# A change to a kernel

A Trainium2 kernel in raw Bass. Each change is traced through the code before it is run; then its result is given, and at the end why.

## The inputs

From the reference program:

~~~python
D_MODEL = 2048
BATCH = 1
SEQ = 512
DEPTH = 1
DEC_BATCH = 8
DEC_SEQ = 1
PAST_LEN = 4096
PAGE_SIZE = 128
A_HEADS = 8
A_KV_HEADS = 2
A_HEAD_DIM = 128
A_WIDTH = A_HEADS * A_HEAD_DIM
IDX_HEADS = 16
IDX_DIM = 64
TOPK_MAX = 256
Q_BLOCK = 128
B_HEADS = 8
B_KDIM = 128
B_VDIM = 128
B_WIDTH = B_HEADS * B_VDIM
CONV_W = 4
CONV_DIM = 2 * B_HEADS * B_KDIM + B_WIDTH
GDN_CHUNK = 64
NORM_EPS = 1e-6
_SPLIT_SIZES = (A_WIDTH, A_KV_HEADS * A_HEAD_DIM, A_KV_HEADS * A_HEAD_DIM, IDX_HEADS * IDX_DIM, IDX_DIM, IDX_HEADS, A_WIDTH,
                CONV_DIM, B_HEADS, B_HEADS, B_WIDTH, D_MODEL, D_MODEL)
N_IN = sum(_SPLIT_SIZES)
kernel_name = 'dsa_gdn_parallel_hybrid_step'
_drawn_inputs = setup_inputs
def setup_inputs(seed: int = 0) -> dict:
    key = jax.random.key(seed)
    ks = jax.random.split(key, 24)
    f32 = jnp.float32
    n_pages = PAST_LEN // PAGE_SIZE
    n_used = DEC_BATCH * n_pages
    n_pool = n_used + max(1, n_used // 4)
    def nrm(k, shape, s=1.0):
        return jax.random.normal(k, shape, f32) * s
    x_prompt = nrm(ks[0], (BATCH, SEQ, D_MODEL))
    x_sample = nrm(ks[1], (DEC_BATCH, DEC_SEQ, D_MODEL))
    cache_k = nrm(ks[2], (DEPTH, n_pool, PAGE_SIZE, A_KV_HEADS, A_HEAD_DIM))
    cache_v = nrm(ks[3], (DEPTH, n_pool, PAGE_SIZE, A_KV_HEADS, A_HEAD_DIM))
    cache_kidx = nrm(ks[4], (DEPTH, n_pool, PAGE_SIZE, IDX_DIM))
    state_conv = nrm(ks[5], (DEPTH, DEC_BATCH, CONV_W - 1, CONV_DIM))
    state_ssm = nrm(ks[6], (DEPTH, DEC_BATCH, B_HEADS, B_KDIM, B_VDIM), 0.05)
    page_table = jax.random.permutation(ks[7], n_pool)[:n_used].reshape(DEC_BATCH, n_pages).astype(jnp.int32)
    pre_norm = 1.0 + nrm(ks[8], (DEPTH, D_MODEL), 0.02)
    post_norm = 1.0 + nrm(ks[9], (DEPTH, D_MODEL), 0.02)
    w_in = nrm(ks[10], (DEPTH, D_MODEL, N_IN), D_MODEL ** -0.5)
    idx_k_norm = 1.0 + nrm(ks[11], (DEPTH, IDX_DIM), 0.02)
    conv_w = nrm(ks[12], (DEPTH, CONV_W, CONV_DIM), CONV_W ** -0.5)
    a_log = jnp.log(jax.random.uniform(ks[13], (DEPTH, B_HEADS), f32, 1.0, 16.0))
    dt = jnp.exp(jax.random.uniform(ks[14], (DEPTH, B_HEADS), f32, math.log(1e-3), math.log(1e-1)))
    dt_bias = dt + jnp.log(-jnp.expm1(-dt))
    gdn_norm = 1.0 + nrm(ks[15], (DEPTH, B_VDIM), 0.02)
    w_pa = nrm(ks[16], (DEPTH, A_WIDTH, D_MODEL), A_WIDTH ** -0.5)
    w_pb = nrm(ks[17], (DEPTH, B_WIDTH, D_MODEL), B_WIDTH ** -0.5)
    w_o = nrm(ks[18], (DEPTH, D_MODEL, D_MODEL), D_MODEL ** -0.5)
    return {'x_prompt': x_prompt, 'x_sample': x_sample, 'cache_k': cache_k, 'cache_v': cache_v,
            'cache_kidx': cache_kidx, 'state_conv': state_conv, 'state_ssm': state_ssm, 'page_table': page_table,
            'pre_norm': pre_norm, 'post_norm': post_norm, 'w_in': w_in, 'idx_k_norm': idx_k_norm, 'conv_w': conv_w,
            'a_log': a_log, 'dt_bias': dt_bias, 'gdn_norm': gdn_norm, 'w_pa': w_pa, 'w_pb': w_pb, 'w_o': w_o}
def setup_inputs(seed=0):
    import zlib
    import numpy as np
    out = dict(_drawn_inputs(seed))
    spreads = {}
    factors = {}
    for name, (base, spread) in spreads.items():
        noise = np.random.default_rng([zlib.crc32(name.encode()), seed]).standard_normal(out[name].shape)
        drawn = base * np.exp(spread * noise) if base else spread * noise
        out[name] = __import__('jax').numpy.asarray(drawn.astype(out[name].dtype))
    for name, factor in factors.items():
        out[name] = (out[name] * factor).astype(out[name].dtype)
    return out
~~~

## The kernel

This version passes the check below. Parts that the changes do not touch are left out, as marked.

~~~python
from contextlib import ExitStack
import concourse.bass as bass
from concourse import mybir
ALU = mybir.AluOpType
ACT = mybir.ActivationFunctionType
F32 = mybir.dt.float32
BF16 = mybir.dt.bfloat16
F16 = mybir.dt.float16
I32 = mybir.dt.int32
U32 = mybir.dt.uint32
AX = mybir.AxisListType.X
P = 128
D = 2048
KT = D // P
NP = 512
NS = 8
T = NP + NS
HALF = T // 2
TT = NP // P
TOK = [P] * TT + [NS]
HD = 128
AH, AKV = 8, 2
GRP = AH // AKV
IH, ID = 16, 64
BH = 8
CONV = 4
CD = 3 * BH * HD
# ... lines 28 to 38 left out
C_ZA = 2640
C_AB = 6736
C_ZB = 6752
C_GA = 7776
# ... lines 43 to 50 stand in the diff
def tok(t):
    return slice(t * P, t * P + TOK[t])
def build(nc, x_prompt, x_sample, cache_k, cache_v, cache_kidx, state_conv, state_ssm, page_table, pre_norm,
          post_norm, w_in, idx_k_norm, conv_w, a_log, dt_bias, gdn_norm, w_pa, w_pb, w_o,
          y_p, y_s, k_p, v_p, kidx_p, conv_p, ssm_p, k_s, v_s, kidx_s, conv_s, ssm_s):
    with ExitStack() as ctx:
        def sb(name, shape, dt=F32):
            return ctx.enter_context(nc.sbuf_tensor(name, shape, dt))
        def sem(name):
            return ctx.enter_context(nc.semaphore(name))
        hT = sb("hT", [P, KT, 2, T], F16)
        raw = sb("raw", [P, 2, KT, P])
        wsp = sb("wsp", [P, 2, 2, KT, P], F16)
        UA = sb("UA", [P, 20, T])
        UB = sb("UB", [P, 32, T])
        idx = sb("idx", [P, TT, NP])
        UAf = UA[:, :, :].rearrange("p a b -> p (a b)")
        UBf = UB[:, :, :].rearrange("p a b -> p (a b)")
        idf = idx[:, :, :].rearrange("p a b -> p (a b)")
        hTf = hT[:, :, :, :].rearrange("p a s b -> p (a s b)").bitcast(F32)
        UA16 = UAf[:, 0:8 * T].bitcast(F16).rearrange("p (k s n) -> p k s n", k=8, s=2)
        UBq16 = UBf[:, U_BQ * T:(U_BQ + 8) * T].bitcast(F16).rearrange("p (k s n) -> p k s n", k=8, s=2)
        mT16 = UBf[:, 16 * T:32 * T].bitcast(F16).rearrange("p (k s n) -> p k s n", k=16, s=2)
# ... lines 74 to 83 left out
        kIT = sb("kIT", [P, T])
# ... lines 85 to 99 left out
        qm = sb("qm", [P, 1088])
# ... lines 101 to 134 left out
        par = UBf[:, 16256:16384]
        QS = UAf[:, U_QI * T:U_QI * T + 8 * T]
# ... lines 137 to 144 left out
        QS = UAf[:, U_QI * T:U_QI * T + 8 * T]
# ... lines 146 to 149 left out
        Ls = idf[0:64, 0:257]
        PTs_s = idf[:, 512:640].rearrange("p (h c) -> p h c", h=2)
        tmpS = idf[:, 640:704]
        kd = idf[:, 0:512].rearrange("p (c n) -> p c n", c=4)
        vb = idf[:, 512:1024].rearrange("p (c n) -> p c n", c=4)
        Ds = idf[:, 1024:1536].rearrange("p (c n) -> p c n", c=4)
        atT = idf[:, 1536:2048].rearrange("p (c n) -> p c n", c=4)
        R2 = UAf[:, U_K * T:U_K * T + 4 * T]
        Mb = [R2[:, 512 * i:512 * i + 512].rearrange("p (c n) -> p c n", c=4) for i in range(4)]
        Yt = qm[:, 0:512].rearrange("p (c n) -> p c n", c=4)
        outn = qm[:, 512:1024].rearrange("p (c n) -> p c n", c=4)
# ... lines 161 to 163 left out
        rr = vnf[:, 640:768]
        vnew = vnf[:, 768:896]
# ... lines 166 to 179 stand in the diff
        Yo = UAf[:, 0:5 * D].rearrange("p (t d) -> p t d", t=5)
        xf = UBf[:, 0:4 * D].rearrange("p (t d) -> p t d", t=4)
# ... lines 182 to 184 left out
        pj = [ctx.enter_context(nc.psum_tensor(f"pj{i}", [P, 2, 512], F32)) for i in range(2)]
# ... lines 186 to 191 left out
        w_hi, w_lo, x_tmp, x_hi = sem("w_hi"), sem("w_lo"), sem("x_tmp"), sem("x_hi")
# ... lines 193 to 196 left out
        proj_done, proj_evac, y_evac = sem("proj_done"), sem("proj_evac"), sem("y_evac")
# ... lines 198 to 224 left out
        waited = sem("waited")
        gate_out = [sem("gate_out0"), sem("gate_out1")]
        gate_in = [sem("gate_in0"), sem("gate_in1")]
        gate_sig = sem("gate_sig")
        mrg, g_nt_in = sem("mrg"), sem("g_nt_in")
        z_silu, gated = sem("z_silu"), sem("gated")
# ... lines 231 to 240 left out
        w_in_v = w_in[0].rearrange("(k p) n -> p k n", p=P)
        pa_v = w_pa[0].rearrange("(k p) n -> p k n", p=P)
        pb_v = w_pb[0].rearrange("(k p) n -> p k n", p=P)
        o_v = w_o[0].rearrange("(k p) n -> p k n", p=P)
        kidx_rows = cache_kidx[0].rearrange("g (q s) d -> (g q) (s d)", s=2)
# ... lines 246 to 251 stand in the diff
        @block.sync
        def _(sp):
            sp.dma_start(par[0:16, :], pre_norm[0].rearrange("(k p) -> k p", p=P)).then_inc(par_in, 16)
            sp.dma_start(par[16:112, :], conv_w[0].rearrange("j (c p) -> (j c) p", p=P)).then_inc(par_in, 16)
            sp.dma_start(par[112:113, :], gdn_norm[0:1, :]).then_inc(par_in, 16)
            for t in range(TT):
                sp.dma_start(x_nat[:, t, :], x_prompt[0, tok(t), :]).then_inc(x_in[t], 16)
            sp.dma_start(x_nat[0:NS, TT, :], x_sample.rearrange("b s d -> (b s) d")).then_inc(x_in[TT], 16)
            sp.dma_start(wa[:, :, 0:80], w_in_v[:, :, C_KI:C_KI + 80]).then_inc(wa_in, 16)
            sp.dma_start(wa[:, :, 80:96], w_in_v[:, :, C_AB:C_AB + 16], ).then_inc(wa_in, 16)
            sp.dma_start(st_nat, state_conv[0].rearrange("b j c -> (b j) c")).then_inc(st_in, 16)
            sp.dma_start(conv_s[0, :, 0:2, :], state_conv[0, :, 1:3, :]).then_inc(cv_out, 16)
            def load(slot, src, dst=None):
                sp.dma_start(raw[:, slot, :, :] if dst is None else dst, src).then_inc(w_in_s[slot], 16)
            def split_free(v):
                sp.wait_ge(w_lo, v)
                sp.sem_inc(waited, 1)
            def in_loads(i, base, col, first=0):
                for u in range(first, 4):
                    split_free(4 * i + (base + u - 1))
                    load(u % 2, w_in_v[:, :, bass.ds(col + P * u + 4 * P * i, P)])
            for u in range(2):
                load(u, w_in_v[:, :, C_Q + P * u:C_Q + P * u + P])
# ... lines 275 to 308 stand in the diff
                    load(u % 2, o_v[:, :, bass.ds(P * u + 4 * P * i, P)])
            sp.wait_ge(y_evac, 32)
            sp.wait_ge(proj_done, G_F)
            for t in range(TT):
                sp.dma_start(xf[:, t, :], x_prompt[0, tok(t), :]).then_inc(x_back, 16)
            sp.dma_start(xfs[0:NS, :], x_sample.rearrange("b s d -> (b s) d")).then_inc(x_back, 16)
            sp.dma_start(postb, post_norm[0:1, :].broadcast_to([P, D])).then_inc(x_back, 16)
            for t in range(5):
                sp.wait_ge(y_fin, t + 1)
                sp.dma_start(y_p[0, tok(t), :] if t < TT else y_s.rearrange("b s d -> (b s) d"),
                             Yo[0:TOK[t], t, :]).then_inc(y_out, 16)
            sp.wait_ge(y_out, 16 * 5)
        @block.gpsimd
        def _(pool):
# ... lines 323 to 353 left out
            g.memset(qm[:, :], 0.0).then_inc(consts, 1)
# ... lines 355 to 411 left out
            for q in range(16):
                if q >= 2:
                    pool.wait_ge(s_op, q - 1)
                g.tensor_tensor(vexp[q % 2], gsm[0:64, 0:2, :].rearrange("p a b -> p (a b)").unsqueeze(1).broadcast_to([64, 4, P]),
                                ident[0:64, 4 * q:4 * q + 4].unsqueeze(2).broadcast_to([64, 4, P]), ALU.mult).then_inc(s_vx, 1)
        @block.tensor
        def _(pe):
# ... lines 419 to 440 left out
            for t in range(5):
                n = TOK[t]
                for k in range(KT):
                    for e, (xs, ws) in enumerate(((0, 0), (0, 1), (1, 0))):
                        m = te.matmul(mb[0][0:n, 96 * t:96 * t + 96], hT[:, k, xs, tok(t)], wa16[:, ws, k, :],
                                      start=(k == 0 and e == 0), stop=(k == KT - 1 and e == 2))
# ... lines 447 to 453 left out
            def project_step(pair, slot, rhs, k, k0=0, kn=KT):
                for ws, xs in ((0, 0), (0, 1), (1, 0)):
                    for half in range(2):
                        m = te.matmul(pj[pair][:, half, 0:HALF], wsp[:, slot, ws, k0 + k, :],
                                      rhs[:, k, xs, half * HALF:half * HALF + HALF],
                                      start=(k == 0 and ws + xs == 0), stop=(k == kn - 1 and ws == 1))
                if k == kn - 1:
                    m.then_inc(proj_done, 1)
            def project(pair, slot, rhs, k0=0, kn=KT):
                for k in range(kn):
                    project_step(pair, slot, rhs, k, k0, kn)
            gate_step = [0]
            def gate_part(n):
                for x in range(n):
# ... lines 468 to 475 stand in the diff
                    pe.wait_ge(w_lo, 4 * i + (u + 1))
                    if not (first and u < 2):
                        pe.wait_ge(proj_evac, 4 * i + (u - 1))
                    project(u % 2, u % 2, hT)
            tiles_b(0, True)
            with pe.Fori(1, 5) as i:
                tiles_b(i, False)
            pe.wait_ge(proj_evac, 20)
# ... lines 484 to 491 left out
            te.matmul(mb[2][:, 0:64], swap[:, :], UA[:, U_QI:U_QI + 8, NP:T], start=True, stop=True).then_inc(q_swap, 1)
# ... lines 493 to 496 left out
            for n in range(48):
# ... lines 498 to 500 left out
                lo = 64 * (hh % 2)
                te.matmul(mb[n % 4][:, 0:P * (t + 1)], UA[lo:lo + 64, U_QI + hh // 2, tok(t)],
                          kIT[lo:lo + 64, 0:P * (t + 1)], start=True, stop=True).then_inc(idx_ps, 1)
            pe.wait_ge(idx_relu, 48)
            def kidx_T(b):
                pe.wait_ge(kraw_in[b % 2], 256 * (b // 2 + 1))
                for q in range(4):
                    if b:
                        pe.wait_ge(kp_sb, 4 * (b - 1) + q + 1)
# ... lines 510 to 515 stand in the diff
                    pe.wait_ge(ks_sum, b - 1)
                for c in range(16):
                    m = te.matmul(pj[0][:, b % 2, 32 * c:32 * c + 32], kTp[b % 2][:, c, :], qblk[:, b, :],
# ... lines 519 to 521 left out
            for b in range(NS):
# ... lines 523 to 528 stand in the diff
            m.then_inc(ks_ps, 1)
# ... lines 530 to 532 left out
                te.matmul(mb[0][:, 0:NS], ones[:, :], srt[:, 0, :], start=True, stop=True).then_inc(cnt_all, 1)
# ... lines 534 to 540 stand in the diff
            srt_pair = t1[:, 0:NS * 17]
# ... lines 542 to 551 left out
            for b in range(NS):
# ... lines 553 to 564 left out
                                  coef[:, :], start=True, stop=True)
# ... lines 566 to 572 stand in the diff
                    pe.wait_ge(lg_max, n - 1)
# ... lines 574 to 582 left out
            def probs_v(n):
# ... lines 584 to 588 left out
                for l in range(t + 1):
                    m = te.matmul(pj[0][:, n % 2, 0:P], vn[:, l, c0:c0 + HD], PTs[:, n % 2, l * P:l * P + P],
                                  start=(l == 0), stop=(l == t))
                m.then_inc(pv_ps, 1)
            NI = AH * TT
# ... lines 594 to 604 stand in the diff
                    pe.wait_ge(sk_sb, b - 1)
# ... lines 606 to 611 left out
                for n in range(AKV):
                    m = te.matmul(pj[1][0:64, 0, 0:257], qm[:, (2 * b + n) * 64:(2 * b + n) * 64 + 64], KTs[:, n, :],
# ... lines 614 to 631 left out
            for q in range(6):
                if q >= 2:
                    pe.wait_ge(cv_sb, q - 1)
                for u in range(4):
                    m = te.transpose(mb[q % 2][0:11, u * P:u * P + P], UB[:, U_BQ + 4 * q + u, NP - 3:T], ident[:, :])
# ... lines 637 to 643 stand in the diff
            def head_sums(n):
# ... lines 645 to 647 left out
                for half in range(2):
                    m = te.matmul(pj[n % 2][:, half, 0:HALF], ones[:, :], nrm[n % 4][:, half * HALF:half * HALF + HALF],
# ... lines 650 to 658 left out
            for h in range(BH):
                for c in range(TT):
                    m = te.matmul(mb[2][:, c * P:c * P + P], gv[:, 0, c * BH + h:c * BH + h + 1].broadcast_to([P, P]),
                                  tri_le[:, :], start=True, stop=True)
                m.then_inc(g_row, 1)
                for c in range(TT):
# ... lines 665 to 668 left out
                    m = te.matmul(pj[0][:, 0, c * P:c * P + P], UB[:, U_BQ + h, tok(c)], UB[:, U_BK + h, tok(c)],
                                  start=True, stop=True)
                m.then_inc(g_pre_ps, 1)
                gate_part(5)
# ... lines 673 to 704 left out
                for c in range(TT):
# ... lines 706 to 721 left out
                    gate_part(1)
# ... lines 723 to 726 left out
                gate_part(2)
# ... lines 728 to 751 left out
            pe.wait_ge(gated, 16)
# ... lines 753 to 768 stand in the diff
            pe.wait_ge(y_evac, 32)
            def out_T(i, j, first):
                pe.wait_ge(proj_evac, 4 * i + (93 + j))
                if not (first and j < 2):
# ... lines 773 to 775 left out
                te.transpose(mb[2 + j % 2][0:NS, 0:P], oT[j % 2][:, NP:T], ident[:, :]).then_inc(oT_ps, 1)
            def out_tiles(i, first):
                for u in range(4):
                    pe.wait_ge(w_lo, 4 * i + (L_F + u + 1))
                    if not (first and u < 2):
                        pe.wait_ge(proj_evac, 4 * i + (92 + u - 1))
                    project(u % 2, u % 2, mT16)
                    if not (first and u == 0):
                        if u:
                            out_T(i, u - 1, first)
# ... lines 786 to 788 left out
            with pe.Fori(1, 4) as i:
# ... lines 790 to 792 left out
        def _(act):
# ... lines 794 to 796 left out
            act.dma_start(alog, a_log[0:1, :].broadcast_to([P, BH])).then_inc(row_in, 16)
            act.dma_start(dtb, dt_bias[0:1, :].broadcast_to([P, BH])).then_inc(row_in, 16)
# ... lines 799 to 808 left out
            def hi(slot, arrived, freed, i=None):
                act.wait_ge(w_in_s[slot], arrived)
                if freed is not None:
                    act.wait_ge(proj_done, freed)
                sc.activation(wsp[:, slot, 0, :, :].rearrange("p k n -> p (k n)"), raw[:, slot, :, :].rearrange("p k n -> p (k n)"),
                              ACT.Copy, scale=W_SC).then_inc(w_hi, 1)
            hi(0, 16, None)
            hi(1, 16, None)
# ... lines 817 to 819 left out
            for e in range(20):
# ... lines 821 to 823 left out
                sc.activation(hT[:, 4 * q:4 * q + 4, 0, tok(t)], xtmp[:, e % 2, :, 0:n], ACT.Copy).then_inc(x_hi, 1)
# ... lines 825 to 828 left out
            sc.activation(kIT[:, NP:T], mb[2][:, 0:NS], ACT.Copy).then_inc(kiT_sb, 1)
# ... lines 830 to 835 stand in the diff
                    hi(u % 2, 32 * i + 16 * ((g0 + u + 2) // 2 + 1), 4 * i + (g0 + u + 1))
            with act.Fori(0, 5) as i:
                evac_in(UA, i, G_B, 0)
# ... lines 839 to 862 left out
            for b in range(NS):
                if b >= 2:
                    act.wait_ge(ks_ps, b - 1)
                for q in range(4):
# ... lines 867 to 872 stand in the diff
            for b in range(NS):
# ... lines 874 to 878 left out
            NI = AH * TT
            for n in range(NI + 1):
                if n < NI:
# ... lines 882 to 885 left out
                if n >= 1:
                    m = n - 1
                    L = P * (m % TT + 1)
                    act.wait_ge(pt_ps, m + 1)
# ... lines 890 to 895 stand in the diff
                    act.wait_ge(sl_ps, b)
# ... lines 897 to 904 left out
            for q in range(6):
# ... lines 906 to 911 left out
                act.dma_start(conv_p[0, 0, :, 512 * q:512 * q + 512], win[0:3, :]).then_inc(cv_out, 16)
# ... lines 913 to 919 stand in the diff
            act.wait_ge(cv_silu, 24)
            act.wait_ge(cv_out, 16 + 32 * 6)
            def norms(n0, n1):
                for b in range(n0, n1, 4):
# ... lines 924 to 927 left out
                    for n in range(b, b + 4):
                        act.wait_ge(nq_ps, n + 1)
                        sc.activation(nrm[n % 4].rearrange("p (h n) -> p h n", h=2), pj[n % 2][:, :, 0:HALF], ACT.Ln, bias=eps_c,
# ... lines 931 to 939 left out
            sc.activation(gv[:, 2, :].rearrange("p (t h) -> p t h", t=5), ab[:, :, 88:96], ACT.Sigmoid).then_inc(dec_e, 1)
            act.wait_ge(dec_a, 2)
# ... lines 942 to 954 stand in the diff
                act.wait_ge(g_y, 7 * h + 1)
                sc.activation(Mb[1], mb[2][:, :].rearrange("p (c n) -> p c n", c=4), ACT.Copy).then_inc(g_nt, 1)
                act.wait_ge(g_tr, 2 * h + 2)
                sc.activation(atT, pj[0][:, 1, :].rearrange("p (c n) -> p c n", c=4), ACT.Copy).then_inc(g_nt, 1)
                for s in range(1, 6):
                    act.wait_ge(g_sq, 11 * h + 2 * s)
# ... lines 961 to 967 stand in the diff
                act.wait_ge(g_oT, h + 1)
# ... lines 969 to 975 stand in the diff
                act.dma_start(Sld[n % 4], state_ssm[0, b0:b0 + 4, h].rearrange("b k v -> k b v")).then_inc(S_in[n % 4], 16)
# ... lines 977 to 1000 left out
            for c in range(16):
# ... lines 1002 to 1028 stand in the diff
            outs(3, False, True)
            act.wait_ge(oT_sb, 16)
# ... lines 1031 to 1039 left out
        def _(dve):
# ... lines 1041 to 1051 left out
            def lo(slot, n):
                dve.wait_ge(w_hi, n)
                ve.scalar_tensor_tensor(out=wsp[:, slot, 1, :, :].rearrange("p k n -> p (k n)"),
                                        in0=raw[:, slot, :, :].rearrange("p k n -> p (k n)"), scalar=W_SC,
                                        in1=wsp[:, slot, 0, :, :].rearrange("p k n -> p (k n)"),
                                        op0=ALU.mult, op1=ALU.subtract).then_inc(w_lo, 1)
# ... lines 1058 to 1074 left out
            for t in range(5):
                n = TOK[t]
                for q in range(4):
# ... lines 1078 to 1081 left out
                    ve.tensor_tensor(xtmp[:, e % 2, :, 0:n], mb[q][:, :].rearrange("p (a b) -> p a b", a=4)[:, :, 0:n],
                                     g_pre[:, 4 * q:4 * q + 4].unsqueeze(2).broadcast_to([P, 4, n]), ALU.mult).then_inc(x_tmp, 1)
# ... lines 1084 to 1118 left out
            qs = UA[:, U_QI:U_QI + 8, NP:T].rearrange("p m b -> p b m")
# ... lines 1120 to 1126 left out
            qmd = qm[:, :].rearrange("p (c x) -> p c x", x=68)
# ... lines 1128 to 1141 left out
            for b in range(NS + 1):
                dve.wait_ge(ks_ps, b + 1)
                if b < NS:
                    link(ve.scalar_tensor_tensor(out=wsum.rearrange("p (c h) -> p c h", h=IH),
                                                 in0=pj[0][:, b % 2, :].rearrange("p (c h) -> p c h", h=IH), scalar=0.0,
                                                 in1=wbc[:, b, :].unsqueeze(1).broadcast_to([P, NPG, IH]),
# ... lines 1148 to 1153 stand in the diff
                                                 in1=wbc[:, :, :], op0=ALU.max, op1=ALU.mult))
                    ve.tensor_reduce(Y[0:1, :, NPG], wsum[0:1, 0:P].rearrange("p (b h) -> p b h", h=IH), AX, ALU.add).then_inc(ks_sum, 1)
# ... lines 1156 to 1178 left out
            with dve.Fori(0, 8) as i:
                for u in range(4):
                    s = 6 * (4 * i + u)
                    ve.tensor_tensor(cand_i[:, :], thr_i[:, :], bit_i[:, bass.ds(4 * i + u, 1)].broadcast_to([P, NS]),
# ... lines 1183 to 1186 left out
                    ve.tensor_tensor(ge3, Yf, thr.unsqueeze(2).broadcast_to([P, NS, NPG + 1]), ALU.is_ge).then_inc(srch, 1)
                    dve.wait_ge(srch, s + 3)
                    ve.tensor_reduce(part, ge3, AX, ALU.add).then_inc(cnt_part, 1)
                    if u % 2 == 0:
                        for t in range(1, TT):
# ... lines 1192 to 1195 left out
                            dve.sem_inc(waited, 1)
# ... lines 1197 to 1199 left out
                            dve.sem_inc(waited, 1)
# ... lines 1201 to 1203 left out
                    dve.wait_ge(srch, s + 4)
                    ve.tensor_scalar(m_i[:, :], dif, 0.0, bit_f[:, bass.ds(4 * i + u, 1)], ALU.is_gt, ALU.mult).then_inc(srch, 1)
# ... lines 1206 to 1212 stand in the diff
            link(ve.tensor_tensor(thm, thm, thr_i[:, :].bitcast(F32), ALU.add))
            link(ve.tensor_scalar(fac, fac, 1.2e-38, None, ALU.mult))
            link(ve.tensor_tensor(thm, thm, fac, ALU.max))
            link(ve.tensor_tensor(thr, thm, sgn, ALU.mult))
            thb = thr.unsqueeze(2).broadcast_to([P, NS, NPG + 1])
# ... lines 1218 to 1272 left out
            NI = AH * TT
            for n in range(NI + 2):
                if n < NI:
# ... lines 1276 to 1283 left out
                if 1 <= n <= NI:
                    m = n - 1
                    dve.wait_ge(p_exp, m + 1)
                    ve.reciprocal(rc[:, m % 2:m % 2 + 1], sm[:, m % 2:m % 2 + 1]).then_inc(p_rc, 1)
                if n >= 2:
# ... lines 1289 to 1294 stand in the diff
            link(ve.tensor_tensor(cols[0:64, 8:16], cols[0:64, 0:8], cgt[0:64, :], ALU.mult))
# ... lines 1296 to 1307 left out
            for n in range(AKV):
                ve.tensor_tensor(tS[:, :, n * GRP:n * GRP + GRP], tS[:, :, n * GRP:n * GRP + GRP],
                                 UA[:, U_V + n, NP:T].unsqueeze(2).broadcast_to([P, NS, GRP]), ALU.mult)
            link(ve.memset(cols[:, 60:62], 0.0))
            dve.wait_ge(so_ps, NS)
            ve.tensor_tensor(UA[:, 0:8, NP:T].rearrange("p h b -> p b h"), mb[3][:, 0:64].rearrange("p (b h) -> p b h", b=NS),
                             tS, ALU.add).then_inc(so_sb, 1)
            dve.wait_ge(cv_ps, 6)
            for c in range(24):
# ... lines 1317 to 1320 left out
                for j in range(3):
# ... lines 1322 to 1324 left out
                    m = ve.scalar_tensor_tensor(out=cv[:, NP:T], in0=stT[:, c, j::3], scalar=conv_col(j, c), in1=cv[:, NP:T],
                                                op0=ALU.mult, op1=ALU.add)
                    if j < 2:
                        link(m)
# ... lines 1329 to 1335 stand in the diff
                sc_ = A_SCALE if n < 8 else (1.0 if n < 16 else gdn_g)
                ve.scalar_tensor_tensor(out=dst, in0=dst, scalar=sc_, in1=nrm[n % 4], op0=ALU.mult, op1=ALU.mult).then_inc(nq_done, 1)
# ... lines 1338 to 1340 left out
            link(ve.tensor_tensor(g3, ab[:, :, 80:88], dtb.unsqueeze(1).broadcast_to([P, 5, BH]), ALU.add))
# ... lines 1342 to 1346 left out
            ve.scalar_tensor_tensor(out=gv[:, 0, :].rearrange("p (t h) -> p t h", t=5), in0=g3, scalar=-1.0,
                                    in1=alog.unsqueeze(1).broadcast_to([P, 5, BH]), op0=ALU.mult, op1=ALU.mult).then_inc(dec_v, 1)
# ... lines 1349 to 1357 left out
            def hc(v, h):
                return v[:, h:32:BH].unsqueeze(2).broadcast_to([P, TT, P])
            c4 = "p (c n) -> p c n"
            for h in range(BH):
                dve.wait_ge(g_row, h + 1)
# ... lines 1363 to 1369 stand in the diff
                dve.wait_ge(g_msk, 2 * h + 1)
                for c in range(TT):
                    e = c * BH + h
# ... lines 1373 to 1376 left out
                ve.tensor_tensor(outn, pj[0][:, 0, :].rearrange(c4, c=4), Di, ALU.mult).then_inc(g_at, 1)
                dve.wait_ge(g_tr, 2 * h + 1)
                ve.tensor_tensor(Yt, mb[2][:, :].rearrange(c4, c=4), ident[:, :].unsqueeze(1).broadcast_to([P, TT, P]),
# ... lines 1380 to 1386 left out
                for c in range(TT):
                    e = c * BH + h
# ... lines 1389 to 1391 left out
                    else:
                        dve.wait_ge(c_ks, 3 * h + c)
# ... lines 1394 to 1400 stand in the diff
                            dve.wait_ge(ssm_out, 16 * h)
                        ve.tensor_copy(Sst, mb[2][:, 0:P]).then_inc(c_s, 1)
                        ve.tensor_copy(outn[:, 0, :], mb[3][:, 0:P]).then_inc(c_o, 1)
                    else:
# ... lines 1405 to 1407 left out
                        ve.scalar_tensor_tensor(out=outn[:, c, :], in0=pj[0][:, 0, c * P:c * P + P], scalar=ecum[:, e:e + 1],
# ... lines 1409 to 1415 stand in the diff
                                 gv[0:NS, src, 32:40].unsqueeze(2).broadcast_to([NS, BH, NS]), id8, ALU.mult)
            kS = UB[:, U_BK:U_BK + 8, NP:T]
            qS = UB[:, U_BQ:U_BQ + 8, NP:T]
            vS = UB[:, U_BV:U_BV + 8, NP:T]
            h8 = "p (h b) -> p h b"
            ve.tensor_tensor(gsm[:, 4, :].rearrange(h8, h=BH), kS, qS, ALU.mult)
            link(ve.tensor_copy(gsm[:, 5, :].rearrange(h8, h=BH), kS))
            ve.tensor_copy(kqs[:, :, 0].rearrange(h8, h=BH), kS)
            ve.tensor_copy(kqs[:, :, 1].rearrange(h8, h=BH), qS).then_inc(s_bc, 1)
# ... lines 1425 to 1431 left out
            link(ve.tensor_tensor(vv.rearrange(h8, h=BH), vS, vv.rearrange(h8, h=BH), ALU.subtract))
# ... lines 1433 to 1435 left out
            ve.tensor_tensor(qS, bt.rearrange(h8, h=BH), qk.rearrange(h8, h=BH), ALU.add).then_inc(s_vn, 1)
# ... lines 1437 to 1447 left out
            for c in range(16):
                dve.wait_ge(z_silu, c + 1)
                dst = UA[:, c, :] if c < 8 else UB[:, U_BQ + c - 8, :]
                z = UB[:, c, :] if c < 8 else UA[:, U_QI + c - 8, :]
                d16 = UA16[:, c] if c < 8 else UBq16[:, c - 8]
                link(ve.tensor_tensor(gtmp, dst, z, ALU.mult))
                link(ve.tensor_scalar(d16[:, 0, :], gtmp, X_SC, None, ALU.mult))
                ve.scalar_tensor_tensor(out=d16[:, 1, :], in0=gtmp, scalar=X_SC, in1=d16[:, 0, :],
                                        op0=ALU.mult, op1=ALU.subtract).then_inc(gated, 1)
                dve.wait_ge(gated, c + 1)
# ... lines 1458 to 1469 stand in the diff
                    dve.wait_ge(mrg, 12 * i + (3 * j + 2))
                    d16 = mT16[:, bass.ds(4 * i + j, 1), :, :]
                    ve.tensor_scalar(d16[:, :, 0, :].rearrange("p a b -> p (a b)"), m1, UNSC * X_SC, None, ALU.mult).then_inc(mrg, 1)
                    dve.wait_ge(mrg, 12 * i + (3 * j + 3))
                    ve.scalar_tensor_tensor(out=d16[:, :, 1, :].rearrange("p a b -> p (a b)"), in0=m1, scalar=UNSC * X_SC,
# ... lines 1475 to 1481 stand in the diff
                for u in range(4):
                    if not (last and u >= 2):
                        lo(u % 2, 4 * i + (L_F + u + 3))
                    dve.wait_ge(oT_ps, 4 * i + (u + 1))
                    col = P * u + 4 * P * i
                    ve.tensor_copy(Yo[:, 0:4, bass.ds(col, P)], mb[u % 2][:, :].rearrange("p (t n) -> p t n", t=4))
                    ve.tensor_copy(Yo[0:NS, 4, bass.ds(col, P)], mb[2 + u % 2][0:NS, 0:P]).then_inc(oT_sb, 1)
            with dve.Fori(0, 3) as i:
# ... lines 1490 to 1503 left out
_OUTS = [(1, NP, D), (NS, 1, D), (1, 1, NP, AKV, HD), (1, 1, NP, AKV, HD), (1, 1, NP, ID), (1, 1, CONV - 1, CD),
         (1, 1, BH, HD, HD), (1, NS, 1, AKV, HD), (1, NS, 1, AKV, HD), (1, NS, 1, ID), (1, NS, CONV - 1, CD),
         (1, NS, BH, HD, HD)]
# ... lines 1507 to 1522 left out
~~~

## The check

Each version is built for the chip and then run in the instruction-level simulator with its race detector on. The run must end, and the outputs must be finite and agree with the reference within bounds. A version can fail by a data race, a semaphore race, a deadlock, NaN or inf, wrong values, a read of memory that it has not written, or a refusal by the build. The simulator fills memory that was never written with NaN and refuses most reads of bytes that still belong to an earlier tile.

## Change 1, to the kernel above

~~~diff
--- before.py
+++ after.py
@@ -43,8 +43,8 @@
 C_GB = 9824
 U_K, U_V, U_QI = 8, 10, 12
 U_BQ, U_BK, U_BV = 8, 16, 24
-G_B, G_C, G_D, G_G, G_E, G_F = 0, 20, 52, 60, 76, 124
-L_C, L_D, L_G, L_E, L_F = 20, 52, 60, 76, 108
+G_B, G_H, G_C, G_A, G_D, G_G, G_E, G_F = 0, 20, 28, 60, 68, 76, 92, 124
+L_F = 108
 W_SC = 256.0
 X_SC = 16.0
 UNSC = 1.0 / (W_SC * X_SC)
@@ -166,14 +166,14 @@
         nrm = [idf[:, 0:T], idf[:, T:2 * T], idf[:, 2 * T:3 * T], qm[:, 0:T]]
         cvt = [idf[:, 2 * T:3 * T], idf[:, T:2 * T]]
         gate = [kIT[:, :], stT[:, :, :].rearrange("p a b -> p (a b)")[:, 0:T]]
-        gate_d = nc.dram_tensor("gate_a", (KT, P, T), F32).ap()
+        gate_e = [UBf[:, 0:T], UBf[:, T:2 * T]]
+        gate_m = [idf[:, 0:T], idf[:, T:2 * T]]
+        gate_d = nc.dram_tensor("gates", (2, KT, P, T), F32).ap()
         Sld = [idf[:, 512 * i:512 * i + 512].rearrange("p (r n) -> p r n", r=4) for i in range(4)]
         vexp = [R2[0:64, 512 * i:512 * i + 512].rearrange("p (r n) -> p r n", r=4) for i in range(2)]
         kns = gv[0:64, 8:12, :].rearrange("p a b -> p (a b)")[:, 0:P]
         kqs = gv[:, 1:5, :].rearrange("p a b -> p (a b)")[:, 0:P].rearrange("p (e t) -> p e t", t=2)
         gtmp = idf[:, 0:T]
-        ga_sb = idf[:, 0:T]
-        gb_sb = [idf[:, T:2 * T], qm[:, T:2 * T]]
         m1 = idf[:, 2 * T:3 * T]
         m2b = qm[:, 0:T]
         oT = [idf[:, 0:T], idf[:, T:2 * T]]
@@ -246,6 +246,8 @@
         ck_rows = cache_k[0].rearrange("g t n d -> (g t) (n d)")
         cv_rows = cache_v[0].rearrange("g t n d -> (g t) (n d)")
         N_CONST = 15
+        def gate_group(f):
+            return G_H + f if f < 8 else G_A + f - 8 if f < 16 else G_G + f - 16
         def nq_ln(n):
             return 8 * (n // 4) + n % 4 + 1
         block = ctx.enter_context(nc.Block())
@@ -275,34 +277,42 @@
             in_loads(0, 0, C_Q, 2)
             with sp.Fori(1, 5) as i:
                 in_loads(i, 0, C_Q)
+            with sp.Fori(0, 2) as i:
+                in_loads(i, G_H, C_GB)
             with sp.Fori(0, 8) as i:
-                in_loads(i, L_C, C_ZA)
+                in_loads(i, G_C, C_ZA)
             with sp.Fori(0, 2) as i:
-                in_loads(i, L_D, C_ZB)
+                in_loads(i, G_A, C_GB + 8 * P)
+            with sp.Fori(0, 2) as i:
+                in_loads(i, G_D, C_ZB)
             with sp.Fori(0, 4) as i:
-                in_loads(i, L_G, C_GA)
-            def gate_back(n, slot):
-                sp.dma_start(gate[slot].unsqueeze(1), gate_d[bass.ds(n, 1)].rearrange("n p t -> p n t")).then_inc(gate_in[slot], 16)
-            def merge_loads(i, first, last):
+                in_loads(i, G_G, C_GA)
+            def merge_load(i, j):
+                col = 4 * P * i + P * j
+                split_free(4 * i + (G_E + j - 1))
+                load(j % 2, pa_v[:, :, bass.ds(col, P)], raw[:, j % 2, 0:8, :])
+                load(j % 2, pb_v[:, :, bass.ds(col, P)], raw[:, j % 2, 8:16, :])
+            def gates_back(i, j, used):
+                if used is not None:
+                    sp.wait_ge(y_evac, used)
+                    sp.sem_inc(waited, 1)
+                n = 4 * i + j
+                for br, dst in ((0, gate[j % 2]), (1, gate_m[j % 2])):
+                    sp.dma_start(dst.unsqueeze(1), gate_d[br, bass.ds(n, 1)].rearrange("n p t -> p n t")).then_inc(gate_in[j % 2], 16)
+            merge_load(0, 0)
+            merge_load(0, 1)
+            for r in range(2):
+                sp.wait_ge(gate_out[r], 16 * 16)
+            sp.wait_ge(gated, 16)
+            gates_back(0, 0, None)
+            gates_back(0, 1, None)
+            for j in range(2, 4):
+                merge_load(0, j)
+                gates_back(0, j, 2 * j - 2)
+            with sp.Fori(1, 4) as i:
                 for j in range(4):
-                    col = 4 * P * i + P * j
-                    split_free(8 * i + (L_E + 2 * j - 1))
-                    load(0, w_in_v[:, :, bass.ds(col + C_GB, P)])
-                    split_free(8 * i + (L_E + 2 * j))
-                    load(1, pa_v[:, :, bass.ds(col, P)], raw[:, 1, 0:8, :])
-                    load(1, pb_v[:, :, bass.ds(col, P)], raw[:, 1, 8:16, :])
-                    if first and j == 0:
-                        for r in range(2):
-                            sp.wait_ge(gate_out[r], 16 * 8)
-                        gate_back(0, 0)
-                    if not (last and j == 3):
-                        sp.wait_ge(gate_sig, 4 * i + (j + 1))
-                        sp.sem_inc(waited, 1)
-                        gate_back(4 * i + (j + 1), (j + 1) % 2)
-            merge_loads(0, True, False)
-            with sp.Fori(1, 3) as i:
-                merge_loads(i, False, False)
-            merge_loads(3, False, True)
+                    merge_load(i, j)
+                    gates_back(i, j, 8 * i + (2 * j - 2))
             with sp.Fori(0, 4) as i:
                 for u in range(4):
                     split_free(4 * i + (L_F + u - 1))
@@ -468,8 +478,8 @@
                     f, k = divmod(gate_step[0], KT)
                     gate_step[0] += 1
                     if k == 0:
-                        pe.wait_ge(w_lo, L_G + f + 1)
-                        pe.wait_ge(proj_evac, G_G + f)
+                        pe.wait_ge(w_lo, gate_group(f) + 1)
+                        pe.wait_ge(proj_evac, gate_group(f))
                     project_step(1, f % 2, hT, k)
             def tiles_b(i, first):
                 for u in range(4):
@@ -510,6 +520,8 @@
                     for u in range(4):
                         m = te.transpose(mb[q][:, u * P:u * P + P], kraw[b % 2][:, 4 * q + u, :], ident[:, :])
                     m.then_inc(kp_ps, 1)
+                    if b:
+                        gate_part(2)
             def kidx_score(b):
                 pe.wait_ge(kp_sb, 4 * (b + 1))
                 if b >= 2:
@@ -523,6 +535,8 @@
                 if b + 1 < NS:
                     kidx_T(b + 1)
                 kidx_score(b)
+                gate_part(8 if b + 1 < NS else 16)
+            pe.wait_ge(proj_evac, G_C)
             for b in range(NS):
                 m = te.matmul(pj[1][:, 0, 16 * b:16 * b + 16], kIT[0:64, NP + b:NP + b + 1].broadcast_to([64, P]),
                               qblk[0:64, b, 0:16], start=True, stop=True)
@@ -534,7 +548,7 @@
             count(1)
             with pe.Fori(0, 8) as i:
                 for u in range(4):
-                    pe.wait_ge(w_lo, 4 * i + (L_C + u + 1))
+                    pe.wait_ge(w_lo, 4 * i + (G_C + u + 1))
                     pe.wait_ge(proj_evac, 4 * i + (G_C + u - 1))
                     project(u % 2, u % 2, hT)
                     count(4 * i + (u + 2))
@@ -566,7 +580,7 @@
                 m.then_inc(row_ps, 1)
             pe.wait_ge(sel_done, 1)
             pe.wait_ge(masks, 1)
-            pe.wait_ge(proj_evac, G_D)
+            pe.wait_ge(proj_evac, G_A)
             def logits(n):
                 h, t = divmod(n, TT)
                 if n >= 2:
@@ -594,11 +608,17 @@
             for n in range(NI + 2):
                 if n < NI:
                     logits(n)
+                    gate_part(1)
                 if 1 <= n <= NI:
                     probs_T(n - 1)
+                    if n < NI:
+                        gate_part(1)
                 if n >= 2:
                     probs_v(n - 2)
+                if n < NI:
+                    gate_part(3 if n == 0 else 2)
             pe.wait_ge(pv_sb, NI)
+            pe.wait_ge(proj_evac, G_D)
             for b in range(NS):
                 pe.wait_ge(kv_in[b % 3], 32 * (b // 3 + 1))
                 if b >= 2:
@@ -637,7 +657,7 @@
                 m.then_inc(cv_ps, 1)
             with pe.Fori(0, 2) as i:
                 for u in range(4):
-                    pe.wait_ge(w_lo, 4 * i + (L_D + u + 1))
+                    pe.wait_ge(w_lo, 4 * i + (G_D + u + 1))
                     pe.wait_ge(proj_evac, 4 * i + (G_D + u - 1))
                     project(u % 2, u % 2, hT)
             pe.wait_ge(proj_evac, G_G)
@@ -753,16 +773,13 @@
             def merge(i, first):
                 for j in range(4):
                     before = not (first and j == 0)
-                    pe.wait_ge(w_lo, 8 * i + (L_E + 2 * j + 1))
+                    pe.wait_ge(w_lo, 4 * i + (G_E + j + 1))
                     if before:
                         pe.wait_ge(y_evac, 8 * i + (2 * j - 1))
-                    project(j % 2, 0, hT)
-                    pe.wait_ge(w_lo, 8 * i + (L_E + 2 * j + 2))
+                    project(0, j % 2, UA16, 0, 8)
                     if before:
                         pe.wait_ge(y_evac, 8 * i + 2 * j)
-                    project(1 - j % 2, 1, UA16, 0, 8)
-                    pe.wait_ge(proj_evac, 4 * i + (G_E + j + 1))
-                    project(j % 2, 1, UBq16, 8, 8)
+                    project(1, j % 2, UBq16, 8, 8)
             merge(0, True)
             with pe.Fori(1, 4) as i:
                 merge(i, False)
@@ -830,6 +847,15 @@
             def evac(dst, pair, done, func=ACT.Copy):
                 act.wait_ge(proj_done, done)
                 sc.activation(dst.rearrange("p (h n) -> p h n", h=2), pj[pair][:, :, 0:HALF], func, scale=UNSC).then_inc(proj_evac, 1)
+            def gate_out_tile(f, place, before=2):
+                x = f - before
+                if x >= 0:
+                    act.wait_ge(gate_out[x % 2], 16 * (x // 2 + 1))
+                done = gate_group(f) + 1
+                evac(place, 1, done)
+                hi(f % 2, 16 * ((done + 1) // 2 + 1) + (16 if f >= 30 else 0), done)
+                act.wait_ge(proj_evac, done)
+                act.dma_start(gate_d[1 - f // 16, f % 16], place).then_inc(gate_out[f % 2], 16)
             def evac_in(U, i, g0, u0):
                 for u in range(4):
                     evac(U[:, bass.ds(4 * i + (u0 + u), 1), :].rearrange("p a b -> p (a b)"), u % 2, 4 * i + (g0 + u + 1))
@@ -867,6 +893,11 @@
                     act.wait_ge(kp_ps, 4 * b + q + 1)
                     sc.activation(kTp[b % 2][:, 4 * q:4 * q + 4, :].rearrange("p a b -> p (a b)"), mb[q][:, :],
                                   ACT.Copy).then_inc(kp_sb, 1)
+                if b:
+                    gate_out_tile(b - 1, gate_e[(b - 1) % 2])
+            gate_out_tile(7, gate_e[1])
+            for r in range(2):
+                act.wait_ge(gate_out[r], 16 * 4)
             act.wait_ge(kv_out, 32 * 5 + 16 * 5)
             with act.Fori(0, 8) as i:
                 evac_in(UB, i, G_C, 0)
@@ -890,6 +921,8 @@
                     if m >= 2:
                         act.wait_ge(pv_ps, m - 1)
                     sc.activation(PTs[:, m % 2, 0:L], mb[2 + m % 2][:, 0:L], ACT.Copy).then_inc(pt_sb, 1)
+                if n < NI and n % TT == 3:
+                    gate_out_tile(8 + n // TT, gate[0], 1)
             for b in range(NS):
                 act.wait_ge(sk_ps, b + 1)
                 if b:
@@ -913,7 +946,7 @@
                 act.dma_start(conv_s[0, :, 2, 512 * q:512 * q + 512], win[3:11, :]).then_inc(cv_out, 16)
             for g_ in range(8):
                 evac(UA[:, U_QI + g_, :], g_ % 2, G_D + g_ + 1)
-                hi(g_ % 2, 16 * ((L_D + g_ + 2) // 2 + 1), G_D + g_ + 1)
+                hi(g_ % 2, 16 * ((G_D + g_ + 2) // 2 + 1), G_D + g_ + 1)
                 for c in range(3 * g_, 3 * g_ + 3):
                     act.wait_ge(cv_acc, c + 1)
                     sc.activation(UB[:, U_BQ + c, :], cvt[c % 2], ACT.Silu).then_inc(cv_silu, 1)
@@ -942,13 +975,6 @@
             link(sc.activation(gv[:, 4, 0:32], gv[:, 3, 0:32], ACT.Exp))
             link(sc.activation(gv[:, 5, 0:32], gv[:, 5, 0:32], ACT.Exp))
             sc.activation(gv[:, 6, 0:32], gv[:, 6, 0:32], ACT.Exp).then_inc(dec_e, 1)
-            def gate_out_tile(f):
-                if f >= 2:
-                    act.wait_ge(gate_out[f % 2], 16 * (f // 2))
-                evac(gate[f % 2], 1, G_G + f + 1)
-                hi(f % 2, 16 * ((L_G + f + 2) // 2 + 1) + (16 if f == 15 else 0), G_G + f + 1)
-                act.wait_ge(proj_evac, G_G + f + 1)
-                act.dma_start(gate_d[f], gate[f % 2]).then_inc(gate_out[f % 2], 16)
             for h in range(BH):
                 act.wait_ge(g_nt_in, h + 1)
                 sc.activation(Di, Di, ACT.Exp, scale=-1.0).then_inc(g_exp, 1)
@@ -961,7 +987,7 @@
                     act.wait_ge(g_m, 6 * h + s)
                     sc.activation(Mb[2 * (s % 2) + 1], mb[1][:, :].rearrange("p (c n) -> p c n", c=4),
                                   ACT.Copy).then_inc(g_mt, 1)
-                gate_out_tile(2 * h)
+                gate_out_tile(16 + 2 * h, gate[0], 2 if h else 1)
                 for c in range(TT):
                     act.wait_ge(c_vps, TT * h + c + 1)
                     sc.activation(vnew, mb[1][:, c * P:c * P + P], ACT.Copy).then_inc(c_vn, 1)
@@ -969,7 +995,7 @@
                 sc.activation(UB[:, U_BQ + h, 0:NP], mb[2][:, :], ACT.Copy).then_inc(g_out, 1)
                 act.wait_ge(c_s, TT * h + TT)
                 act.dma_start(ssm_p[0, 0, h], Sst).then_inc(ssm_out, 16)
-                gate_out_tile(2 * h + 1)
+                gate_out_tile(16 + 2 * h + 1, gate[1])
             act.wait_ge(ssm_out, 16 * BH)
             def load_S(q, n):
                 h, b0 = q // 2, 4 * (q % 2)
@@ -1002,27 +1028,24 @@
                 z = UB[:, c, :] if c < 8 else UA[:, U_QI + c - 8, :]
                 sc.activation(z, z, ACT.Silu).then_inc(z_silu, 1)
             act.wait_ge(gated, 16)
-            act.sem_inc(gate_sig, 1)
-            W0 = 16 * (L_E // 2)
+            W0 = 16 * (G_E // 2)
             def merge(i, last):
                 for j in range(4):
-                    e_ = last and j == 3
-                    evac(gb_sb[j % 2], j % 2, 12 * i + (G_E + 3 * j + 1), ACT.Sigmoid)
-                    hi(0, 64 * i + (W0 + 16 * (j + 2)), 12 * i + (G_E + 3 * j + 1))
-                    act.wait_ge(gate_in[j % 2], 32 * i + 16 * (j // 2 + 1))
-                    sc.activation(ga_sb, gate[j % 2], ACT.Sigmoid).then_inc(gate_sig, 1)
-                    hi(1, 128 * i + (W0 + 32 * (j + 2) - (16 if e_ else 0)), 12 * i + (G_E + 3 * j + 3))
+                    act.wait_ge(gate_in[j % 2], 64 * i + 32 * (j // 2 + 1))
+                    for g_ in (gate, gate_m):
+                        sc.activation(g_[j % 2], g_[j % 2], ACT.Sigmoid).then_inc(gate_sig, 1)
+                    hi(j % 2, 64 * i + (W0 + 32 * ((j + 2) // 2 + 1) - (16 if last and j >= 2 else 0)), 8 * i + (G_E + 2 * j + 2))
             with act.Fori(0, 3) as i:
                 merge(i, False)
             merge(3, True)
-            W_F = [W0 + 16 * 16, W0 + 32 * 16]
+            W_F = W0 + 32 * 8
             def outs(i, first, last):
                 for u in range(4):
                     if not (first and u < 2):
                         act.wait_ge(oT_ps, 4 * i + (u - 1))
                     evac(oT[u % 2], u % 2, 4 * i + (G_F + u + 1))
                     if not (last and u >= 2):
-                        hi(u % 2, 32 * i + (W_F[u % 2] + 16 * ((u + 2) // 2 + 1)), 4 * i + (G_F + u + 1))
+                        hi(u % 2, 32 * i + (W_F + 16 * ((u + 2) // 2 + 1)), 4 * i + (G_F + u + 1))
             outs(0, True, False)
             with act.Fori(1, 3) as i:
                 outs(i, False, False)
@@ -1148,6 +1171,7 @@
                                                  op0=ALU.max, op1=ALU.mult))
                     ve.tensor_reduce(Y[:, b, 0:NPG], wsum.rearrange("p (c h) -> p c h", h=IH), AX, ALU.add).then_inc(ks_sum, 1)
                     dve.wait_ge(ks_sum, b + 1)
+                    lo(b % 2, G_H + b + 3)
                 else:
                     link(ve.scalar_tensor_tensor(out=wsum[:, 0:P].rearrange("p (b h) -> p b h", h=IH),
                                                  in0=pj[1][:, 0, 0:P].rearrange("p (b h) -> p b h", h=IH), scalar=0.0,
@@ -1206,7 +1230,7 @@
                     dve.wait_ge(srch, s + 5)
                     ve.tensor_tensor(thr_i[:, :], thr_i[:, :], m_i[:, :], ALU.bitwise_or).then_inc(srch, 1)
                     dve.wait_ge(srch, s + 6)
-                    lo(u % 2, 4 * i + (L_C + u + 3))
+                    lo(u % 2, 4 * i + (G_C + u + 3))
             link(ve.tensor_scalar(fac, sgn, 0.0, None, ALU.is_lt))
             link(ve.tensor_scalar(dif, fac, 0.7 * 2.0 ** -23, None, ALU.mult))
             link(ve.tensor_tensor(thm, thr_i[:, :].bitcast(F32), dif, ALU.mult))
@@ -1289,6 +1313,9 @@
                     m = n - 2
                     dve.wait_ge(pv_ps, m + 1)
                     ve.tensor_copy(UA[:, m // TT, tok(m % TT)], pj[0][:, m % 2, 0:P]).then_inc(pv_sb, 1)
+                if n >= 5 and n % TT == 1:
+                    x = n // TT - 1
+                    lo(x % 2, G_A + x + 3)
             dve.wait_ge(sl_ps, NS)
             link(ve.tensor_copy(Ls, pj[1][0:64, 0, 0:257]))
             fl, f2 = cols[0:64, 18:19], cols[0:64, 19:20]
@@ -1329,7 +1356,7 @@
                         dve.wait_ge(cv_samp, 3 * c + j + 1)
                 m.then_inc(cv_acc, 1)
                 if c % 3 == 2:
-                    lo(c // 3 % 2, L_D + c // 3 + 3)
+                    lo(c // 3 % 2, G_D + c // 3 + 3)
             def norm_mul(n):
                 dve.wait_ge(nq_rt, nq_ln(n) + 4)
                 dst = UB[:, U_BQ + n, :] if n < 16 else UB[:, U_BQ + n - 16, :]
@@ -1363,7 +1390,7 @@
                 link(ve.tensor_tensor(Di, mb[2][:, :].rearrange(c4, c=4), hc(cum, h), ALU.subtract))
                 ve.tensor_scalar(Di, Di, 0.0, None, ALU.max).then_inc(g_nt_in, 1)
                 if h:
-                    lo(1, L_G + 2 * h + 2)
+                    lo(1, G_G + 2 * h + 2)
                 dve.wait_ge(g_pre_ps, h + 1)
                 ve.tensor_tensor(kd, mb[0][:, :].rearrange(c4, c=4), hc(kdec, h), ALU.mult)
                 ve.tensor_tensor(vb, mb[1][:, :].rearrange(c4, c=4), hc(beta, h), ALU.mult)
@@ -1394,7 +1421,7 @@
                         ve.scalar_tensor_tensor(out=rr, in0=mb[0][:, c * P:c * P + P], scalar=nbe[:, e:e + 1], in1=vb[:, c, :],
                                                 op0=ALU.mult, op1=ALU.add).then_inc(c_r, 1)
                     if c == 2:
-                        lo(0, L_G + 2 * h + 3)
+                        lo(0, G_G + 2 * h + 3)
                     dve.wait_ge(c_st, n + 1)
                     if c == 0:
                         if h:
@@ -1409,7 +1436,7 @@
                                                 in1=outn[:, c, :], op0=ALU.mult, op1=ALU.add).then_inc(c_o, 1)
                     dve.wait_ge(c_s, n + 1)
             dve.wait_ge(g_out, BH)
-            lo(1, L_G + 2 * BH + 2)
+            lo(1, G_G + 2 * BH + 2)
             id8 = ident[0:NS, 0:NS].unsqueeze(1).broadcast_to([NS, BH, NS])
             for src, slot in ((0, 2), (2, 3)):
                 ve.tensor_tensor(gsm[0:NS, slot, :].rearrange("p (h b) -> p h b", h=BH),
@@ -1458,12 +1485,12 @@
             h2 = "p (h n) -> p h n"
             def merge(i):
                 for j in range(4):
-                    lo(0, 8 * i + (L_E + 2 * j + 3))
-                    dve.wait_ge(proj_done, 12 * i + (G_E + 3 * j + 2))
-                    dve.wait_ge(gate_sig, 4 * i + (j + 2))
-                    ve.tensor_tensor(m1.rearrange(h2, h=2), pj[1 - j % 2][:, :, 0:HALF], ga_sb.rearrange(h2, h=2), ALU.mult).then_inc(y_evac, 1)
-                    dve.wait_ge(proj_done, 12 * i + (G_E + 3 * j + 3))
-                    ve.tensor_tensor(m2b.rearrange(h2, h=2), pj[j % 2][:, :, 0:HALF], gb_sb[j % 2].rearrange(h2, h=2), ALU.mult).then_inc(mrg, 1)
+                    dve.wait_ge(proj_done, 8 * i + (G_E + 2 * j + 1))
+                    dve.wait_ge(gate_sig, 8 * i + (2 * j + 1))
+                    ve.tensor_tensor(m1.rearrange(h2, h=2), pj[0][:, :, 0:HALF], gate[j % 2].rearrange(h2, h=2), ALU.mult).then_inc(y_evac, 1)
+                    dve.wait_ge(proj_done, 8 * i + (G_E + 2 * j + 2))
+                    dve.wait_ge(gate_sig, 8 * i + (2 * j + 2))
+                    ve.tensor_tensor(m2b.rearrange(h2, h=2), pj[1][:, :, 0:HALF], gate_m[j % 2].rearrange(h2, h=2), ALU.mult).then_inc(mrg, 1)
                     dve.wait_ge(y_evac, 8 * i + (2 * j + 1))
                     dve.wait_ge(mrg, 12 * i + (3 * j + 1))
                     ve.tensor_tensor(m1, m1, m2b, ALU.add).then_inc(mrg, 1)
@@ -1475,7 +1502,7 @@
                                             in1=d16[:, :, 0, :].rearrange("p a b -> p (a b)"),
                                             op0=ALU.mult, op1=ALU.subtract).then_inc(y_evac, 1)
                     dve.wait_ge(y_evac, 8 * i + (2 * j + 2))
-                    lo(1, 8 * i + (L_E + 2 * j + 4))
+                    lo(j % 2, 4 * i + (G_E + j + 3))
             with dve.Fori(0, 4) as i:
                 merge(i)
             def back(i, last):
~~~

### Trace

1. The diff in order.
- Constants: G_H=20, G_C=28, G_A=60, G_D=68, G_G=76, G_E=92, G_F=124, L_F=108.
- Buffers: `gate_e` is UBf[0:2T], `gate_m` is idf[0:2T], and `gate_d` gets two planes.
- SP: loads are reordered, and merge loads pa+pb into one slot with a gate pair read back.
- PE: `gate_part` is added in kidx and attention; merge runs two projections per tile.
- ACT: `gate_out_tile` is generalised to 32 tiles, and merge keeps only sigmoids and one `hi`.
- DVE: new `lo` calls in the kidx and attention loops; merge reads `gate` and `gate_m`.

2. Do the PE step counts fill whole tiles? In kidx, each of b=0..6 gives 4*2 steps in `kidx_T(b+1)` plus 8, which is 16. b=7 gives 16, so f=0..7 are complete. In attention, n=0 gives 1+3 and n=1..31 give 1+1+2, so four per n and 16 per four n: f=8..15 complete at n=3,7,..,31. The gdn phase continues at f=16, which `gate_group` maps to 76. Exact.

3. Weight thresholds. f=0: done=21, and `hi` waits 16*(22//2+1)=192; group 22 is the 12th load of slot 0. f=7: done=28, group 29, 16*15=240, the 15th load of slot 1. DVE b=0 does `lo(0, 23)` and b=7 does `lo(1, 30)`; the search then starts at 31. For f=8, `hi` waits 16*32 for group 62. DVE n=5 does `lo(0, 63)`, and n=33 (inside NI+2=34) does `lo(1, 70)`. Phase D starts at 71. The counts join up.

4. Can the kidx loop deadlock? PE needs proj_evac 21 for f=1 inside `kidx_T(2)`, q=0. ACT reaches `gate_out_tile(0)` at b=1 after kp_ps 8, already raised by `kidx_T(1)`, and then needs proj_done 21, raised at the end of PE's b=0. kp_sb 5 comes from ACT's b=1 copies, ahead of the gate tile. f=2 needs w_lo 23, from DVE b=0 after ks_ps 1 and w_hi 23; neither needs f=2. f=7 needs w_lo 28, from DVE b=5, whose w_hi 28 comes from ACT b=6; proj_evac 27 comes from ACT b=7. Every edge points backwards.

5. Attention loop. At n=3 ACT has issued the copy for m=2, then waits proj_done 61, raised by PE at the end of its n=3. PE's `probs_v(1)` needs an older copy. f=9 begins at PE n=4 and needs proj_evac 61 (ACT n=3) and w_lo 62 (the last search `lo`, 28+31+3=62). f=10 begins at n=8 and needs w_lo 63 from DVE n=5. f=15 begins at n=28 and needs w_lo 68 from DVE n=25, whose w_hi comes from ACT n=23. No cycle on the printed waits.

6. PSUM. Kidx scores use pj[0] and the transposes use mb; gate tiles use pair 1. `pe.wait_ge(proj_evac, G_C)` precedes the pj[1] new-key scores. Probabilities use `pj[0][:, n % 2, 0:P]`, and `pe.wait_ge(proj_evac, G_D)` precedes `pj[1][0:64, 0, 0:257]`. The Trainium skill's PSUM page makes the bank and quadrant the unit to guard; pair 1 shares no bank with pair 0. The destination of `logits` is left out.

7. Reuse of `gate[0]` (kIT) during attention: its last printed reads are the new-key matmuls. ACT writes it after proj_done 61, and the skill says matmuls complete in program order, so those reads are over. f=8 waits gate_out[1]>=64. f=9..15 each wait on their predecessor (before=1). f=16 waits gate_out[1]>=128 for f=15, and f=17 waits the same into stT. f=18 waits gate_out[0]>=144. Each semaphore has one store in flight at a time: gate_out[0] from f=6 is drained at 64 before f=8.

8. Do `gate_e` writes hit live UB bytes? They cover UBf[0:1040] and now precede `act.wait_ge(kv_out, 32 * 5 + 16 * 5)`, which formerly guarded the first printed UB evacuations. Whether K/V staging, kraw or kTp sits at those offsets is in omitted lines. The later overwrite by phase C is guarded by both gate_out>=64. This stays a residual risk.

9. Merge weights. Before group 92 each slot has 46 loads, 736. f=30: 16*(92//2+1)+16=768=736+32. f=31 gives the same in slot 1. In merge j=0, W0+64 is the second pair. For i=3, j=2, 192+W0+96-16=W0+272, which is eight pairs plus one single load. W_F=W0+256 then gives 32 more at u=0. `lo` begins at 95 and ends at 110, and out begins at 111. All agree.

10. Merge readback. SP waits both gate_out at 256 (16 stores each), then gated 16, so the last read of gtmp in idf[0:T] is over before `gate_m[0]` is filled. gate_m[1] overlaps old Sld space. z_silu, hence gated, follows ACT's state phase, whose store waits are in omitted lines. gate_in per slot rises 32 per tile; ACT waits 64i+32*(j//2+1). Tile n waits y_evac 2n-2, the final increment of tile n-2: tile 2 waits 2, tile 15 waits 28. Both products are read by then. The next pair cannot start before ACT has passed its earlier wait.

11. Merge PSUM, with the old proj_evac wait removed. First tile: might pj[1] still hold f=31? `pe.wait_ge(gated, 16)` follows z_silu, which ACT issues after the f=31 evacuation, so it is drained. Later, pair 0 waits y_evac 8i+2j-1 (m1 product done) and pair 1 waits 8i+2j (after m2b). DVE waits proj_done 93, 94 for tile 0 and 123, 124 for tile 15. gate_sig 1, 2 for tile 0 matches the two sigmoids, gate first and then gate_m. `hi` waits the second projection, so the shared slot is free.

12. SP order in merge: tile 0 and 1 weights are issued before the gate_out waits, so ACT's f=30 and f=31 `hi` are served. merge_load(0,2) needs w_lo 93, and merge_load(1,0) needs 95 from DVE tile 0. ACT's tile 0 `hi` needs only load 2 and proj_done 94. No cycle.

13. Tail: proj_evac stands at 92 before out, since merge evacuates none, and PE waits 92+u-1 and 93+j. oT reuses gate_m; ACT writes it after proj_done 125, which follows PE's y_evac 32. Column and plane agree: f<16 goes to plane 1 (GB) with pj[1] from pb, and f>=16 to plane 0 (GA) with pa.

14. No printed line fails. The riskiest new access is ACT's write to `gate_e`; its end of life is closed by `act.wait_ge(gate_out[r], 16 * 4)`, but its start depends on an unseen layout. A race there would be the first alternative. Forecast: the check passes.

Verdict before the run: it passes the check (chance of passing: 75 in 100).

### Result

The version passed the check.

## Why change 1 passed

A near version failed with a data race:

~~~text
RaceCondition: Single-core race (core 0)
WRITE(kIT) without proper synchronization with prior op READ(kIT) that updates gate_out1 to 128, but this WRITE only waited on gate_out1 >= 112. The prior op is SDMA packets on HWDGE queue of Activation (qActDynamicHW) engines 0,1,2,3,4,5,6,7,8,9,10,11,12,13,14,15 (#34 on engine 0).
Prior Instruction I-11923 : ACT DMACopy wait:S[proj_evac]>=68 out=[dt.float32@gates_set+2063360:[[520, 128], [1, 520]]] in=[dt.float32@kIT_set:[[520, 128], [1, 520]]] queue=qActDynamicHW mode=Copy oob_is_err=True cce_op=AluOpType.bypass single_packet=False ant_dge_precooked=True  update:S[gate_out1]+=16
[cut]
~~~

From that version to this one:

~~~diff
--- before.py
+++ after.py
@@ -988,5 +988,5 @@
                     sc.activation(Mb[2 * (s % 2) + 1], mb[1][:, :].rearrange("p (c n) -> p c n", c=4),
                                   ACT.Copy).then_inc(g_mt, 1)
-                gate_out_tile(16 + 2 * h, gate[0])
+                gate_out_tile(16 + 2 * h, gate[0], 2 if h else 1)
                 for c in range(TT):
                     act.wait_ge(c_vps, TT * h + c + 1)
~~~

The easiest place to break is the store buffer at the join between attention and the delta-rule heads. In attention every tile goes through `gate[0]` (`kIT`), while stores alternate semaphores by `gate_out[f % 2]`. Tile 15 therefore leaves `kIT` on `gate_out[1]`, its eighth store, which ends at 128. Tile 16 also evacuates into `gate[0]`.

With the default `before=2`, tile 16 has x=14 and waits `gate_out[0]` >= 128, which covers tile 14 only. The last wait on the other semaphore was tile 14's, x=13, for 112. The near version's message says this: a WRITE of `kIT` that "only waited on gate_out1 >= 112" against a DMA read that brings it to 128, the DMACopy that waits `S[proj_evac]>=68`, which is tile 15.

Here `gate_out_tile(16 + 2 * h, gate[0], 2 if h else 1)` makes x=15 at h=0, so ACT waits `gate_out[1]` >= 128 before the evacuation. From h=1 on, buffers and semaphores both alternate, so a distance of 2 is right. Attention passes 1 at every call, and tile 8 waits 64 for tile 7.

The rule comes from the message and from the DMA page: the full count on a transfer's own semaphore shows that all its data has landed, and so that it has finished reading its source.

The trace in hindsight. The forecast was right. Step 7 decided it: it lists tile 16's wait on `gate_out[1]` at 128 for tile 15, exactly what the near version lacked. The totals hold: 16 stores on each `gate_out`, 768 for tile 30's `hi`, W0+272 at the last-but-one merge tile, `lo` counts 95 to 110.

Steps 5, 6, 8 and 10 lean on left-out lines: the attention waits, the banks of `logits`, the contents of UB under `gate_e`, and the store waits of the state phase. The pass settles these doubts for the simulator only. A run on the chip is not run.

To carry over. When tiles staged through one buffer signal on alternating semaphores, check at each change of staging pattern that the next write waits on the semaphore of the last transfer that read that same buffer, at its own full count.
